# A change to a kernel

A Trainium2 kernel in Tile for eight cores. Each change is traced through the code before it is run; then its result is given, and at the end why.

## The inputs

From the reference program:

~~~python
D_MODEL = 1024
BATCH = 1
SEQ = 1024
DEPTH = 2
DEC_BATCH = 1
DEC_SEQ = 512
PAST_LEN = 128
N_META = 16
HEAD_DIM = 64
BLOCK = 128
WINDOW = 128
ROPE_THETA = 10000.0
EPS = 1e-6
NEG_INF = -1e30
A_WIDTH = D_MODEL // 2
A_HEADS = A_WIDTH // HEAD_DIM
A_KV_HEADS = A_HEADS // 4
A_GROUP = A_HEADS // A_KV_HEADS
B_WIDTH = D_MODEL - A_WIDTH
B_VDIM = 2 * HEAD_DIM
B_HEADS = B_WIDTH // B_VDIM
MIX_WIDTH = A_WIDTH + B_WIDTH
A_Q = A_HEADS * HEAD_DIM
A_KV = A_KV_HEADS * HEAD_DIM
B_QK = 2 * B_HEADS * HEAD_DIM
IN_SIZES = (A_Q, A_KV, A_KV, A_WIDTH, B_QK, B_QK, B_WIDTH, B_WIDTH)
IN_WIDTH = A_Q + 2 * A_KV + A_WIDTH + 2 * B_QK + 2 * B_WIDTH
kernel_name = 'hymba_style_window_gqa_diff_attn_encoder'
_drawn_inputs = setup_float32
def setup_float32(seed: int = 0) -> dict:
    key = jax.random.key(0)
    ks = jax.random.split(key, 14)
    f32 = jnp.float32
    return {
        'x_prompt': jax.random.normal(ks[0], (BATCH, SEQ, D_MODEL), f32),
        'x_sample': jax.random.normal(ks[1], (DEC_BATCH, DEC_SEQ, D_MODEL), f32),
        'meta_tokens': jax.random.normal(ks[2], (N_META, D_MODEL), f32),
        'w_in': jax.random.normal(ks[3], (DEPTH, D_MODEL, IN_WIDTH), f32) * D_MODEL ** -0.5,
        'w_out': jax.random.normal(ks[4], (DEPTH, MIX_WIDTH, D_MODEL), f32) * MIX_WIDTH ** -0.5,
        'pre_norm_g': 1.0 + 0.02 * jax.random.normal(ks[5], (DEPTH, D_MODEL), f32),
        'post_norm_g': 1.0 + 0.02 * jax.random.normal(ks[6], (DEPTH, D_MODEL), f32),
        'sink_logits': 0.5 * jax.random.normal(ks[7], (DEPTH, A_HEADS), f32),
        'lambda_q1': 0.1 * jax.random.normal(ks[8], (DEPTH, HEAD_DIM), f32),
        'lambda_k1': 0.1 * jax.random.normal(ks[9], (DEPTH, HEAD_DIM), f32),
        'lambda_q2': 0.1 * jax.random.normal(ks[10], (DEPTH, HEAD_DIM), f32),
        'lambda_k2': 0.1 * jax.random.normal(ks[11], (DEPTH, HEAD_DIM), f32),
        'subln_g': 1.0 + 0.02 * jax.random.normal(ks[12], (DEPTH, B_VDIM), f32),
    }
def setup_float32(seed=0):
    import zlib
    import numpy as np
    out = dict(_drawn_inputs(seed))
    spreads = {}
    factors = {}
    for name, (base, spread) in spreads.items():
        noise = np.random.default_rng([zlib.crc32(name.encode()), seed]).standard_normal(out[name].shape)
        drawn = base * np.exp(spread * noise) if base else spread * noise
        out[name] = __import__('jax').numpy.asarray(drawn.astype(out[name].dtype))
    for name, factor in factors.items():
        out[name] = (out[name] * factor).astype(out[name].dtype)
    return out
def setup_inputs():
    return {k: jnp.asarray(v).astype(jnp.bfloat16) for k, v in setup_float32(0).items()}
~~~

## The kernel

This version passes the check below. Parts that the changes do not touch are left out, as marked.

~~~python
import math
import numpy as np
import ml_dtypes
import concourse.bass as bass
from concourse import mybir
F32 = mybir.dt.float32
BF = mybir.dt.bfloat16
ALU = mybir.AluOpType
ACTF = mybir.ActivationFunctionType
AX = mybir.AxisListType
NC8 = ("core_a", "core_b", "hbm")
GROUPS = [list(range(8))]
EPS = 1e-6
T = 196
# ... lines 15 to 49 left out
def kernel(tc, ins, outs):
    nc = tc.nc
    V, A, P, G = nc.vector, nc.scalar, nc.tensor, nc.gpsimd
    tab_d = nc.inline_tensor(_tables(), name="ropetab")
    cst_d = nc.inline_tensor(_consts(), name="constmat")
    FS = {"P": 128, "S": 68}
    T0 = {"P": 0, "S": 128}
    SC = 0.125
    def after(d, trig):
        tc.add_manual_dep(
            d.ins, trig.ins.name,
            mybir.DependencyInfo(mybir.DependencyClass.Sync, mybir.DependencyReason.DATA),
            reason="dma order")
    with tc.sbuf_pool(name="const", bufs=1) as cp, \
            tc.sbuf_pool(name="wts", bufs=1) as wp, \
            tc.sbuf_pool(name="act", bufs=1) as ap, \
            tc.sbuf_pool(name="dbl", bufs=2) as dp, \
            tc.psum_pool(name="ps", bufs=1) as pp:
        def big(name):
            return pp.tile([128, 2, 512], F32, name=name, tag="big", bufs=2)
        def acc(name, dt=F32):
            return pp.tile([128, 512 if dt == F32 else 1024], dt, name=name, tag="acc", bufs=3)
        def misc(name, dt=F32):
            return pp.tile([128, 512 if dt == F32 else 1024], dt, name=name, tag="misc", bufs=1)
        A.preload_act_table_set(LOADSETS)
        with tc.manual_schedule():
            xa = ap.tile([128, 1024], BF, name="xa", tag="xa")
            xb = ap.tile([68, 1024], BF, name="xb", tag="xb")
# ... lines 78 to 89 stand in the diff
            w_specs = {"kv": (512, 256), "bk": (1792, 512), "bv": (2304, 512), "aq": (0, 512), "bq": (1280, 512),
                       "ag": (768, 512), "bg": (2816, 512)}
            W = {}
            def load_w(l, nm):
                off, n = w_specs[nm]
                if nm in ("aq", "ag"):
                    W[nm[1], l] = wp.tile([128, 8, 1024], BF, name=f"w_{nm}{l}", tag=f"w_{nm}")
                if nm[1] in "qg":
                    lo = 512 * (nm[0] == "b")
                    t = W[nm[1], l][:, :, lo:lo + 512]
                else:
                    t = wp.tile([128, 8, n], BF, name=f"w_{nm}{l}", tag=f"w_{nm}")
                src = w_in[l].rearrange("(k p) c -> p k c", p=128)
                W[nm, l] = t
                return [nc.sync.dma_start(out=t[:, :, :], in_=src[:, :, off:off + n])]
            def load_wout(l):
                t = wp.tile([128, 8, 1024], BF, name=f"w_out{l}", tag="w_out")
                W["out", l] = t
                src = w_out[l].rearrange("(k p) c -> p k c", p=128)
# ... lines 109 to 117 stand in the diff
            nc.gpsimd.dma_start(out=sinkt[:], in_=ins["sink_logits"].rearrange("l o -> (l o)").partition_broadcast(128))
            lamv = cp.tile([128, 4, 128], BF, name="lamv")
            for i, nm in enumerate(("lambda_q1", "lambda_k1", "lambda_q2", "lambda_k2")):
                nc.gpsimd.dma_start(out=lamv[:, i, :], in_=ins[nm].rearrange("l d -> (l d)").partition_broadcast(128))
            pgb = cp.tile([128, 1024], BF, name="pgb")
            nc.gpsimd.dma_start(out=pgb[:], in_=ins["post_norm_g"][1].partition_broadcast(128))
            epst = cp.tile([128, 2], F32, name="epst")
            V.memset(epst[:, 0:1], EPS)
            V.memset(epst[:, 1:2], 1.0)
            vm = cp.tile([128, 2], F32, name="vm")
            V.tensor_copy(vm[:], cst[:, 640:642])
            vec = cp.tile([128, 34], F32, name="vec")
            def vectors(r0, r1):
                pv = misc(f"pvec{r0}", BF)
                n = r1 - r0
                P.transpose(pv[:, 0:n], (vrow2 if r0 else vrow)[:], ident[0:n, 0:n])
                V.tensor_copy(vec[:, r0:r1], pv[:, 0:r1 - r0])
            vectors(0, 16)
            def pre_g(l, c):
                return vec[:, 8 * l + c:8 * l + c + 1]
            def post_g(l, c):
                return vec[:, 16 + 8 * l + c:16 + 8 * l + c + 1]
# ... lines 140 to 154 left out
            PAs = {s: ap.tile([128, FS[s] // 16 if s == "P" else 4, 3, 128], BF, name=f"PA{s}") for s in "PS"}
# ... lines 156 to 160 left out
            xT, hT, sq = {}, {}, {}
            def newT(d, nm, s, l, bufs=2):
                d[s] = dp.tile([128, 8, FS[s]], BF, name=f"{nm}{s}{l}", tag=f"{nm}{s}", bufs=bufs)
                return d[s]
            for s, x, n in (("S", xb, 68), ("P", xa, 128)):
                F = FS[s]
                newT(xT, "xT", s, 0), newT(hT, "hT", s, 0), newT(sq, "sq", s, 0, 1)
                pt = acc(f"ptx{s}", BF)
# ... lines 169 to 171 left out
                g_b = vec[:, 0:8].unsqueeze(2).to_broadcast([128, 8, F])
                A.activation(sq[s][:], ptv, ACTF.Square)
                V.tensor_tensor(hT[s][:], ptv, g_b, ALU.mult)
                V.tensor_copy(xT[s][:], ptv)
            def rsqrt(out, in_, n, nparts=128, tmp=None):
                t = out if tmp is None else tmp
                A.activation(t, in_, ACTF.Ln, bias=epst[0:nparts, 0:1], scale=1.0 / n)
                A.activation(out, t, ACTF.Exp, scale=-0.5)
            sublns = cp.tile([128, 2], F32, name="sublns")
            lam_init = [0.8 - 0.6 * math.exp(-0.3 * l) for l in range(2)]
            nlam = cp.tile([128, 2], F32, name="nlam")
            es = cp.tile([128, 2], F32, name="es")
            def small_vectors():
                vectors(16, 34)
                for l in range(2):
                    V.tensor_scalar(sublns[:, l:l + 1], vec[:, 32 + l:33 + l], 1.0 - lam_init[l], None, ALU.mult)
                lprod = cp.tile([128, 2, 2, 64], F32, name="lprod")
                V.tensor_tensor(lprod[:].rearrange("p a l d -> p a (l d)"), lamv[:, 0::2, :], lamv[:, 1::2, :], ALU.mult)
                lsum = cp.tile([128, 2, 2], F32, name="lsum")
                V.tensor_reduce(lsum[:].rearrange("p a l -> p (a l)"), lprod[:].rearrange("p a l d -> p (a l) d"), AX.X, ALU.add)
                A.activation(lsum[:], lsum[:], ACTF.Exp)
                V.tensor_tensor(nlam[:], lsum[:, 1, :], lsum[:, 0, :], ALU.subtract)
                for l in range(2):
                    V.tensor_scalar(nlam[:, l:l + 1], nlam[:, l:l + 1], -lam_init[l], None, ALU.add)
# ... lines 196 to 202 stand in the diff
                    for c in range(8):
                        P.matmul(pss[:, 0:F], ones, sq[s][:, c, :], start=(c == 0), stop=(c == 7))
                    if s == "P":
                        for c in range(8):
                            P.matmul(pss[:, F:F + 1], sq[s][:, c, :], ones[:, 0:1], start=(c == 0), stop=(c == 7))
                    n = F + (s == "P")
                    r = dp.tile([128, n], F32, name=f"rstd{s}{l}", tag=f"rstd{s}", bufs=1)
                    rsqrt(r[:], pss[:, 0:n], 1024)
                    rstd[s] = r[:, 0:F]
                    rtk[s] = r[:, F:n]
                    c2 = dp.tile([128, 2, F], BF, name=f"cs{s}{l}", tag=f"cs{s}", bufs=1)
                    V.tensor_tensor(c2[:], tab[:, :, T0[s]:T0[s] + F], rstd[s].unsqueeze(1).to_broadcast([128, 2, F]), ALU.mult)
                    cs[s] = c2
                def proj(out, w, n, s):
                    F = FS[s]
                    for k in range(8):
                        for i in range(n):
                            P.matmul(out[:, i * F:(i + 1) * F], w[:, k, 128 * i:128 * i + 128], hT[s][:, k, :],
                                         start=(k == 0 and i == 0), stop=(k == 7), skip_group_check=True)
                    return out[:, 0:n * F].rearrange("p (i t) -> p i t", t=F)
                def rope(src, n, outf, s, name):
                    F = FS[s]
                    raw = dp.tile([128, 4, F], BF, name=name + "raw", tag="raw" + s)
                    A.activation(raw[:, 0:n, :], src, ACTF.Copy)
                    def fin():
                        t1 = dp.tile([128, 4, F], BF, name=name + "t1", tag="t1" + s)
                        t2 = dp.tile([128, 4, F], BF, name=name + "t2", tag="t2" + s)
                        pr = acc(f"{name}rot")
                        prv = pr[:, 0:n * F].rearrange("p (b t) -> p b t", t=F)
                        P.matmul(prv, rot, raw[:, 0:n, :], start=True, stop=True)
                        V.tensor_tensor(t1[:, 0:n, :], raw[:, 0:n, :], cs[s][:, 0, :].unsqueeze(1).to_broadcast([128, n, F]), ALU.mult)
                        V.tensor_tensor(t2[:, 0:n, :], prv, cs[s][:, 1, :].unsqueeze(1).to_broadcast([128, n, F]), ALU.mult)
                        return outf(t1, t2)
                    return fin
                sndk, sndq, sbv, sav, K, rv, rav, ra, rb = {}, {}, {}, {}, {}, {}, {}, {}, {}
                for s in "SP":
                    F = FS[s]
                    sndk[s] = dp.tile([128, 8, F], BF, name=f"sndk{s}{l}", tag=f"sndk{s}", bufs=1)
                    sndq[s] = dp.tile([128, 8, F], BF, name=f"sndq{s}{l}", tag=f"sndq{s}", bufs=1)
                    K[s] = dp.tile([128, 8, F], BF, name=f"K{s}{l}", tag=f"K{s}", bufs=1)
                    ra[s] = dp.tile([F, 8, 64], BF, name=f"ra{s}{l}", tag=f"ra{s}", bufs=1)
                    rb[s] = dp.tile([F, 8, 128], BF, name=f"rb{s}{l}", tag=f"rb{s}", bufs=1)
                F = FS["S"]
                sbv = dp.tile([128, 8, F], BF, name=f"sbv{l}", tag="sbv", bufs=1)
                sav = dp.tile([64, 8, F], BF, name=f"sav{l}", tag="sav", bufs=1)
                rbv = dp.tile([128, 8, F], BF, name=f"rbv{l}", tag="rbv", bufs=1)
                rav = dp.tile([64, 8, F], BF, name=f"rav{l}", tag="rav", bufs=1)
                rvP = dp.tile([128, 8, 194], BF, name=f"rvP{l}", tag="rvP", bufs=1)
                shared = [K["S"][:], K["P"][:], rbv[:], rav[:], rvP[:], ra["S"][:], ra["P"][:], rb["S"][:], rb["P"][:]]
                shared += [Q[h, s][64 * (h == "B"):64 * (h == "B") + 64] for h in "AB" for s in "PS"]
                with tc.collective(replica_groups=GROUPS, shared_outs=shared, sems=15 if l == 0 else 13) as cc:
                    nsem = [0]
                    def a2a(dst, src, pat="R p S f -> S p R f"):
                        sem = cc.sems[nsem[0]]
                        nsem[0] += 1
# ... lines 258 to 268 stand in the diff
                            V.tensor_tensor(akc[:], t1[:, 0, :], t2[:, 0, :], ALU.add)
                            V.tensor_copy(sndk[s][0:64, 0:4, :], akc[0:64, :].unsqueeze(1).to_broadcast([64, 4, F]))
                            V.tensor_copy(sndk[s][0:64, 4:8, :], akc[64:128, :].unsqueeze(1).to_broadcast([64, 4, F]))
                            if s == "S":
                                avc = dp.tile([128, F], BF, name=f"avc{l}", tag="avc", bufs=1)
                                V.tensor_tensor(avc[:], t[:, 1, :], rstd[s], ALU.mult)
                                V.tensor_copy(sav[:, 0:4, :], avc[0:64, :].unsqueeze(1).to_broadcast([64, 4, F]))
                                V.tensor_copy(sav[:, 4:8, :], avc[64:128, :].unsqueeze(1).to_broadcast([64, 4, F]))
# ... lines 277 to 293 stand in the diff
                                done["q" + str(h), s] = V.tensor_tensor(sndq[s][64 * h:64 * h + 64, e::2, :], t1[r], t2[r], ALU.add)
                            r = slice(64 * h, 64 * h + 64)
                            a2a(Q["AB"[h], s][r], sndq[s][r])
                        return rope(t, 4, out_q, s, f"q{h}{s}{l}")
                    def stage_v(s):
                        t = big(f"pv{s}{l}")
                        F = FS[s]
                        if s == "S":
                            tv = proj(t[:, 0, :], W["bv", l], 4, s)
                        else:
                            for k in range(8):
                                P.matmul(t[:, 1, 0:128], hT[s][:, k, :], W["kv", l][:, k, 128:256], start=(k == 0), stop=(k == 7))
                            for k in range(8):
                                P.matmul(t[:, 0, :], hT[s][:, k, :], W["bv", l][:, k, :], start=(k == 0), stop=(k == 7))
                        def fin():
                            if s == "S":
                                V.tensor_tensor(sbv[:, 0::2, :], tv, rstd[s].unsqueeze(1).to_broadcast([128, 4, F]), ALU.mult)
                                done["v", s] = V.tensor_copy(sbv[:, 1::2, :], sbv[:, 0::2, :])
                                a2a(rbv[:], sbv[:])
                                return
                            sv = sndv[:].rearrange("p (a b) f -> p a b f", b=4)
                            avt = t[:, 1, 0:128].rearrange("p (a d) -> p a d", d=64).unsqueeze(2).to_broadcast([128, 2, 4, 64])
                            A.activation(sv[:, :, :, 129:193], avt, ACTF.Copy, scale=rtk[s])
                            bvt = t[:, 0, :].rearrange("p (a d) -> p a d", d=128)
                            V.tensor_scalar(sndv[:, 0::2, 0:128], bvt, rtk[s], None, ALU.mult)
                            done["v", s] = V.tensor_copy(sndv[:, 1::2, 0:128], sndv[:, 0::2, 0:128])
                            a2a(rvP[:], sndv[:])
                        return fin
                    gate = {}
                    def stage_gate(s, h):
# ... lines 324 to 348 stand in the diff
                            for i in range(n):
                                c = slice(128 * (j0 + i), 128 * (j0 + i) + 128)
                                P.transpose(ptv[:, i, 0:128], rvx[:, c], ident)
                                P.transpose(ptv[:, i, 128:192], rax[:, c], ident[0:64, 0:64])
                            if j0 == 0:
                                A.activation(VBs[:, 0:4, 0:128], ptv[:, :, 0:128], ACTF.Copy)
                                V.tensor_copy(VAs[:, 0:4, 0:64], ptv[:, :, 128:192])
                            else:
                                for i in range(2):
                                    V.tensor_scalar(VBs[:, 4 + i, 0:128], ptv[:, 0, 0:128], vm[:, i:i + 1], None, ALU.mult)
                                    V.tensor_scalar(VAs[:, 4 + i, 0:64], ptv[:, 0, 128:192], vm[:, i:i + 1], None, ALU.mult)
                    NB = {"P": 8, "S": 4}
                    def ksrc(s, j):
                        if j == NB[s]:
                            return Kx[:, 512:640]
                        return K["P"][:, j, :] if s == "P" else Kx[:, 128 * j:128 * j + 128]
                    def vsrc(h, s, j):
                        t = VAs if h == "A" else VBs
                        if j == NB[s]:
                            return t[:, 4 + (s == "S"), :]
                        if s == "S":
                            return t[:, j, :]
                        return rvP[:, j, 129:194] if h == "A" else rvP[:, j, 0:129]
# ... lines 372 to 386 left out
                    def send_o(s, half):
                        dst = (ra if half == "A" else rb)[s]
                        return a2a(dst[0:128 if s == "P" else 64], so[half, s][:])
                    def steps_A(s):
                        nb = NB[s]
                        ro = 0 if s == "P" else 8
                        so["A", s] = dp.tile([128 if s == "P" else 64, 8, 64], BF, name=f"soA{s}{l}", tag=f"soA{s}", bufs=1)
# ... lines 394 to 470 left out
                    def pipeline(steps, extra={}):
                        for i in range(len(steps) + 2):
                            if i < len(steps):
                                steps[i][0]()
                            if i in extra:
                                extra[i]()
                            if i >= 2:
                                steps[i - 2][1]()
                    def step_metas():
                        groups = []
                        def scores():
                            ms = misc("ms")
                            col = 0
                            for h, w in (("B", 129), ("A", 65)):
                                for s in "PS":
                                    c0 = 64 + 2 * (s == "S")
# ... lines 487 to 517 left out
                    og = {}
                    ow = {}
                    def owner_diff(s):
                        n = FS[s] if (l == 0 or s == "P") else 64
                        b = rb[s]
                        dd = dp.tile([128, 4, 128], F32, name=f"dd{l}{s}", tag="dd", bufs=1)
                        V.scalar_tensor_tensor(dd[0:n], b[0:n, 1::2, :], nlam[0:n, l:l + 1], b[0:n, 0::2, :], ALU.mult, ALU.add)
                        dsq = dp.tile([128, 4, 128], F32, name=f"dsq{l}{s}", tag="dsq", bufs=1)
                        A.activation(dsq[0:n], dd[0:n], ACTF.Square)
                        dss = dp.tile([128, 4], F32, name=f"dss{l}{s}", tag="dss")
                        V.tensor_reduce(dss[0:n], dsq[0:n], AX.X, ALU.add)
                        rsqrt(dss[0:n], dss[0:n], 128, n)
                        dn = dp.tile([128, 4, 128], BF, name=f"dn{l}{s}", tag="dn")
                        V.tensor_tensor(dn[0:n], dd[0:n], dss[0:n].unsqueeze(2).to_broadcast([n, 4, 128]), ALU.mult)
                        ow[s] = dn
                    def owner_T(s):
                        n = FS[s] if (l == 0 or s == "P") else 64
                        og[s] = dp.tile([128, 8, FS[s]], BF, name=f"og{s}{l}", tag=f"og{s}", bufs=1)
                        pt = misc(f"pt{s}{l}", BF)
                        ptv = pt[:].rearrange("p (c t) -> p c t", t=128)
                        a2 = ra[s][0:n].rearrange("p r d -> p (r d)")
                        for c in range(4):
                            P.transpose(ptv[:, c, 0:n], a2[:, 128 * c:128 * c + 128], ident[0:n, 0:n])
                        for c in range(4):
                            P.transpose(ptv[:, 4 + c, 0:n], ow[s][0:n, c, :], ident[0:n, 0:n])
# ... lines 543 to 585 stand in the diff
                        ys[s] = ap.tile([n, 1024], BF, name="y" + s)
                        t = big(f"py{s}")
                        for k in range(8):
                            for h in range(2):
                                P.matmul(t[0:n, h, :], og[s][:, k, 0:n], wo[:, k, 512 * h:512 * h + 512], start=(k == 0), stop=(k == 7))
                        jk = dp.tile([128, 1024], BF, name=f"jk{s}", tag="pb", bufs=3)
                        yss = dp.tile([128, 1], F32, name=f"yss{s}", tag="yss")
                        tv = t[0:n].rearrange("p a b -> p (a b)")
                        A.activation(jk[0:n], tv, ACTF.Square, accum_out=yss[0:n])
                        rsqrt(yss[0:n], yss[0:n], 1024, n)
# ... lines 596 to 609 stand in the diff
                        def go():
                            g = f(*args)
# ... lines 612 to 647 stand in the diff
                        fP = out0("P")
                    else:
                        prenorm("S")
# ... lines 651 to 669 stand in the diff
            with tc.collective(replica_groups=GROUPS, shared_outs=[ea[:], eb[:]], sems=2) as cc:
                inc = cc.remote_dma_broadcast_einops(eb[:], ys["S"][:], remote_sem=cc.sems[1], repeat="R p f -> S p R f")
                cc.wait_inc(cc.sems[1], inc, acquire=[eb[:]])
                inc = cc.remote_dma_broadcast_einops(ea[:], ys["P"][:], remote_sem=cc.sems[0], repeat="R p f -> S p R f")
                cc.wait_inc(cc.sems[0], inc, acquire=[ea[:]])
            nc.scalar.dma_start(out=outs[1][0].rearrange("(r p) d -> p r d", p=64), in_=eb[:])
            nc.sync.dma_start(out=outs[0][0].rearrange("(r p) d -> p r d", p=128), in_=ea[:])
~~~

## The check

Each version is built for the chip and then run in the instruction-level simulator with its race detector on. The run must end, and the outputs must be finite and agree with the reference within bounds. A version can fail by a data race, a semaphore race, a deadlock, NaN or inf, wrong values, a read of memory that it has not written, or a refusal by the build. The simulator fills memory that was never written with NaN and refuses most reads of bytes that still belong to an earlier tile. Tile gives a tile its slot at its first write; tiles of one tag take their slots in the order in which the code first writes them, while other ready work may be reordered; a deadlock over slots is found when the kernel is built.

## Change 1, to the kernel above

~~~diff
--- before.py
+++ after.py
@@ -78,12 +78,15 @@
             cst = cp.tile([128, 642], BF, name="cst")
             vrow = cp.tile([16, 128], BF, name="vrow")
             vrow2 = cp.tile([18, 128], BF, name="vrow2")
-            nc.scalar.dma_start(out=vrow[:], in_=ins["pre_norm_g"].rearrange("l (c p) -> (l c) p", p=128))
+            pid = nc.scalar.partition_id()
+            tab = cp.tile([128, 2, T], F32, name="tab")
+            nc.scalar.dma_start(out=tab[:], in_=tab_d[bass.ds(pid, 1), :, :, :].rearrange("o p a t -> (o p) a t"))
             nc.sync.dma_start(out=xb[0:64, :], in_=ins["x_sample"][0])
-            nc.scalar.dma_start(out=cst[:], in_=cst_d[:, :])
+            nc.sync.dma_start(out=cst[:], in_=cst_d[:, :])
+            nc.sync.dma_start(out=xa[:], in_=ins["x_prompt"][0])
             nc.gpsimd.dma_start(out=xb[64:66, :], in_=ins["meta_tokens"][:, :])
             nc.gpsimd.dma_start(out=xb[66:68, :], in_=ins["meta_tokens"][:, :])
-            nc.sync.dma_start(out=xa[:], in_=ins["x_prompt"][0])
+            nc.gpsimd.dma_start(out=vrow[:], in_=ins["pre_norm_g"].rearrange("l (c p) -> (l c) p", p=128))
             masks = cst[:, 384:640].rearrange("p (d t) -> p d t", t=128)
             ident, rot, ones = cst[:, 0:128], cst[:, 128:256], cst[:, 256:384]
             w_in, w_out = ins["w_in"], ins["w_out"]
@@ -109,9 +112,6 @@
                 return [nc.sync.dma_start(out=t[:, :, 512 * h:512 * h + 512], in_=src[:, :, 512 * h:512 * h + 512]) for h in range(2)]
             for nm in ("kv", "bk", "aq", "bq", "bv"):
                 load_w(0, nm)
-            pid = nc.scalar.partition_id()
-            tab = cp.tile([128, 2, T], F32, name="tab")
-            nc.scalar.dma_start(out=tab[:], in_=tab_d[bass.ds(pid, 1), :, :, :].rearrange("o p a t -> (o p) a t"))
             nc.gpsimd.dma_start(out=vrow2[0:16, :], in_=ins["post_norm_g"].rearrange("l (c p) -> (l c) p", p=128))
             nc.gpsimd.dma_start(out=vrow2[16:18, :], in_=ins["subln_g"][:, :])
             sinkt = cp.tile([128, 2], BF, name="sinkt")
@@ -196,7 +196,7 @@
                 A.activation(es[:], sinkt[:], ACTF.Exp)
             for l in range(2):
                 if l == 0:
-                    rstd, cs, rtk = {}, {}, {}
+                    rstd, cs, rtk, ys = {}, {}, {}, {}
                 def prenorm(s, l=l):
                     F = FS[s]
                     pss = misc(f"pss{s}{l}")
@@ -258,11 +258,9 @@
                         inc = cc.remote_dma_broadcast_einops(dst, src, remote_sem=sem, rearrange=pat)
                         cc.wait_inc(sem, inc, acquire=[dst])
                         return cc.last_trigger
-                    tk = {}
                     done = {}
                     def stage_kv(s):
-                        tk[s] = big(f"pk{s}{l}")
-                        t = proj(tk[s][:, 0, :], W["kv", l], 2 if s == "S" else 1, s)
+                        t = proj(big(f"pkv{s}{l}")[:, 0, :], W["kv", l], 2 if s == "S" else 1, s)
                         F = FS[s]
                         def out_ak(t1, t2):
                             akc = dp.tile([128, F], BF, name=f"akc{s}{l}", tag=f"akc{s}", bufs=1)
@@ -277,17 +275,15 @@
                                 a2a(rav[:], sav[:])
                         return rope(t[:, 0:1, :], 1, out_ak, s, f"ak{s}{l}")
                     def stage_bk(s):
-                        t = proj(tk[s][:, 1, :], W["bk", l], 4, s)
+                        t = proj(big(f"pbk{s}{l}")[:, 0, :], W["bk", l], 4, s)
                         def out_bk(t1, t2):
                             V.tensor_tensor(sndk[s][64:128, 0::2, :], t1[0:64], t2[0:64], ALU.add)
                             done["k", s] = V.tensor_tensor(sndk[s][64:128, 1::2, :], t1[64:128], t2[64:128], ALU.add)
                             a2a(K[s][:], sndk[s][:])
                         return rope(t, 4, out_bk, s, f"bk{s}{l}")
                     def stage_q(s, h):
-                        if h == 0:
-                            tk[s] = big(f"pq{s}{l}")
                         nm = "aq" if h == 0 else "bq"
-                        t = proj(tk[s][:, h, :], W[nm, l], 4, s)
+                        t = proj(big(f"pq{h}{s}{l}")[:, 0, :], W[nm, l], 4, s)
                         def out_q(t1, t2):
                             for e in range(2):
                                 r = slice(64 * e, 64 * e + 64)
@@ -324,25 +320,30 @@
                         F = FS[s]
                         if h == 0:
                             gate[s] = dp.tile([128, 8, F], BF, name=f"gate{s}{l}", tag=f"gate{s}", bufs=1)
-                            tk["g" + s] = big(f"pg{s}{l}")
-                        t = proj(tk["g" + s][:, h, :], W["ag" if h == 0 else "bg", l], 4, s)
+                        t = proj(big(f"pg{h}{s}{l}")[:, 0, :], W["ag" if h == 0 else "bg", l], 4, s)
                         F = FS[s]
-                        z = dp.tile([128, 4, F], BF, name=f"z{s}{l}{h}", tag="z" + s)
-                        e = dp.tile([128, 4, F], F32, name=f"e{s}{l}{h}", tag="e" + s, bufs=1)
-                        V.tensor_tensor(z[:], t, rstd[s].unsqueeze(1).to_broadcast([128, 4, F]), ALU.mult)
-                        V.tensor_scalar(e[:], z[:], -40.0, None, ALU.max)
-                        A.activation(e[:], e[:], ACTF.Exp, scale=-1.0)
-                        A.activation(e[:], e[:], ACTF.Ln, bias=epst[:, 1:2])
-                        sg = dp.tile([128, 4, F], BF, name=f"sg{s}{l}{h}", tag="sg" + s)
-                        A.activation(sg[:], e[:], ACTF.Exp, scale=-1.0)
-                        return lambda: V.tensor_tensor(gate[s][:, 4 * h:4 * h + 4, :], sg[:], z[:], ALU.mult)
+                        def fin():
+                            z = dp.tile([128, 4, F], BF, name=f"z{s}{l}{h}", tag="z" + s)
+                            e = dp.tile([128, 4, F], F32, name=f"e{s}{l}{h}", tag="e" + s, bufs=1)
+                            V.tensor_tensor(z[:], t, rstd[s].unsqueeze(1).to_broadcast([128, 4, F]), ALU.mult)
+                            V.tensor_scalar(e[:], z[:], -40.0, None, ALU.max)
+                            A.activation(e[:], e[:], ACTF.Exp, scale=-1.0)
+                            A.activation(e[:], e[:], ACTF.Ln, bias=epst[:, 1:2])
+                            sg = dp.tile([128, 4, F], BF, name=f"sg{s}{l}{h}", tag="sg" + s)
+                            A.activation(sg[:], e[:], ACTF.Exp, scale=-1.0)
+                            def fin2():
+                                V.tensor_tensor(gate[s][:, 4 * h:4 * h + 4, :], sg[:], z[:], ALU.mult)
+                            return fin2
+                        return fin
                     Kx = ap.tile([128, 640], BF, name=f"Kx{l}", tag="Kx")
                     rvx = ap.tile([128, 640], BF, name=f"rvx{l}", tag="rvx")
                     rax = ap.tile([64, 640], BF, name=f"rax{l}", tag="rax")
+                    def unpack(dst, src, n):
+                        V.tensor_copy(dst[:, 0:512].rearrange("p (r t) -> p r t", t=64), src[0:n, :, 0:64])
+                        V.tensor_copy(dst[:, 512:640].rearrange("p (r t) -> p r t", t=16), src[0:n, :, 52:68])
                     def operands_S():
-                        for dst, src, n in ((Kx, K["S"], 128), (rax, rav, 64), (rvx, rbv, 128)):
-                            V.tensor_copy(dst[:, 0:512].rearrange("p (r t) -> p r t", t=64), src[0:n, :, 0:64])
-                            V.tensor_copy(dst[:, 512:640].rearrange("p (r t) -> p r t", t=16), src[0:n, :, 52:68])
+                        unpack(rax, rav, 64)
+                        unpack(rvx, rbv, 128)
                         for j0, n in ((0, 4), (4, 1)):
                             pt = acc(f"pvt{l}{j0}", BF)
                             ptv = pt[:].rearrange("p (c t) -> p c t", t=256)
@@ -543,43 +544,45 @@
                         V.tensor_tensor(og[s][:, 0:4, 0:n], ptv[:, 0:4, 0:n], gate[s][:, 0:4, 0:n], ALU.mult)
                         V.scalar_tensor_tensor(og[s][:, 4:8, 0:n], ptv[:, 4:8, 0:n], sublns[:, l:l + 1], gate[s][:, 4:8, 0:n], ALU.mult, ALU.mult)
                     def out0(s):
-                        F = FS[s]
-                        wo = W["out", 0]
-                        t = big(f"po{s}")
-                        tv = t[:, :, 0:4 * F].rearrange("p a (b t) -> p a b t", t=F)
-                        sq2 = dp.tile([128, 8, F], BF, name=f"sqo{s}", tag=f"sq{s}", bufs=1)
-                        pog = dp.tile([128, 8, F], BF, name=f"pog{s}", tag=f"pog{s}", bufs=1)
-                        for c in range(8):
-                            for k in range(8):
-                                P.matmul(tv[:, c // 4, c % 4, :], wo[:, k, 128 * c:128 * c + 128], og[s][:, k, :], start=(k == 0), stop=(k == 7))
-                            A.activation(pog[:, c, :], tv[:, c // 4, c % 4, :], ACTF.Copy, scale=post_g(0, c))
-                            if c % 2:
-                                A.activation(sq2[:, c - 1:c + 1, :], tv[:, c // 4, c % 4 - 1:c % 4 + 1, :], ACTF.Square)
-                        xo, x1 = xT[s], newT(xT, "xT", s, 1)
+                        F = FS[s] if l == 0 else 64
+                        wo = W["out", l]
+                        sq2 = dp.tile([128, 8, F], BF, name=f"sqo{s}{l}", tag=f"sq{s}", bufs=1)
+                        pog = dp.tile([128, 8, F], BF, name=f"pog{s}{l}", tag=f"pog{s}", bufs=1)
+                        for c0 in range(0, 8, 2):
+                            t = acc(f"po{s}{l}{c0}")
+                            tv = t[:, 0:2 * F].rearrange("p (b t) -> p b t", t=F)
+                            for c in range(c0, c0 + 2):
+                                for k in range(8):
+                                    P.matmul(tv[:, c - c0, :], wo[:, k, 128 * c:128 * c + 128], og[s][:, k, 0:F], start=(k == 0), stop=(k == 7))
+                            A.activation(sq2[:, c0:c0 + 2, :], tv, ACTF.Square)
+                            for c in range(c0, c0 + 2):
+                                A.activation(pog[:, c, :], tv[:, c - c0, :], ACTF.Copy, scale=post_g(l, c))
                         def fin1():
-                            pso = misc(f"pso{s}")
+                            pso = misc(f"pso{s}{l}")
                             for c in range(8):
                                 P.matmul(pso[:, 0:F], ones, sq2[:, c, :], start=(c == 0), stop=(c == 7))
-                            rs2f = dp.tile([128, F], F32, name=f"rs2f{s}", tag=f"rs2f{s}", bufs=1)
-                            rs2 = dp.tile([128, F], BF, name=f"rs2{s}", tag=f"rs2{s}", bufs=1)
+                            rs2f = dp.tile([128, F], F32, name=f"rs2f{s}{l}", tag=f"rs2f{s}", bufs=1)
+                            rs2 = dp.tile([128, F], BF, name=f"rs2{s}{l}", tag=f"rs2{s}", bufs=1)
                             rsqrt(rs2[:], pso[:, 0:F], 1024, tmp=rs2f[:])
-                            newT(hT, "hT", s, 1), newT(sq, "sq", s, 1, 1)
+                            xo, x1 = xT[s], newT(xT, "xT", s, l + 1)
+                            if l == 0:
+                                newT(hT, "hT", s, 1), newT(sq, "sq", s, 1, 1)
                             for h in range(2):
                                 cs4 = slice(4 * h, 4 * h + 4)
                                 V.tensor_tensor(pog[:, cs4, :], pog[:, cs4, :], rs2[:].unsqueeze(1).to_broadcast([128, 4, F]), ALU.mult)
-                                V.tensor_tensor(x1[:, cs4, :], pog[:, cs4, :], xo[:, cs4, :], ALU.add)
-                                A.activation(sq[s][:, cs4, :], x1[:, cs4, :], ACTF.Square)
-                                for c in range(4 * h, 4 * h + 4):
-                                    V.tensor_scalar(hT[s][:, c, :], x1[:, c, :], pre_g(1, c), None, ALU.mult)
+                                V.tensor_tensor(x1[:, cs4, 0:F], pog[:, cs4, :], xo[:, cs4, 0:F], ALU.add)
+                                if l == 0:
+                                    A.activation(sq[s][:, cs4, :], x1[:, cs4, :], ACTF.Square)
+                                    for c in range(4 * h, 4 * h + 4):
+                                        V.tensor_scalar(hT[s][:, c, :], x1[:, c, :], pre_g(1, c), None, ALU.mult)
                         return fin1
-                    x1s, ys = {}, {}
-                    def x1_tokens(s):
+                    x1s = {}
+                    def to_tokens(dst, s):
                         n = 128 if s == "P" else 64
-                        x1s[s] = ap.tile([n, 1024], BF, name="x1" + s, tag="xa" if s == "P" else "xb")
                         pt = acc("x1t" + s, BF)
                         for c in range(8):
                             P.transpose(pt[0:n, 128 * c:128 * c + 128], xT[s][:, c, 0:n], ident)
-                        A.activation(x1s[s][:], pt[0:n, :], ACTF.Copy)
+                        A.activation(dst[:], pt[0:n, :], ACTF.Copy)
                     def out1(s):
                         n = 128 if s == "P" else 64
                         wo = W["out", 1]
@@ -596,14 +599,11 @@
                         yn = dp.tile([128, 1024], BF, name=f"yn{s}", tag="yn", bufs=1)
                         V.scalar_tensor_tensor(yn[0:n], tv, yss[0:n], pgb[0:n], ALU.mult, ALU.mult)
                         V.tensor_tensor(ys[s][:], yn[0:n], x1s[s][:], ALU.add)
-                    def run(items, flush=True):
-                        pend = None
-                        for it in items:
-                            f = it()
-                            if pend:
-                                pend()
-                            pend = f
-                        pend()
+                    def run(items):
+                        pend = []
+                        for it in list(items) + [None] * 3:
+                            new = [it()] if it else []
+                            pend = [f for f in [g() for g in pend] if callable(f)] + new
                     def k_(f, *a):
                         return lambda: f(*a)
                     def with_loads(f, args, key, *loads):
@@ -612,36 +612,39 @@
                             def h():
                                 r = g()
                                 for nm in loads:
-                                    for d in (load_wout(0) if nm == "out" else load_w(l, nm)):
+                                    for d in (load_wout(l) if nm == "out" else load_w(l, nm)):
                                         after(d, done[key])
                                 return r
                             return h
                         return go
+                    def smalls():
+                        g = stage_q("S", 1)
+                        def h():
+                            r = g()
+                            small_vectors()
+                            return r
+                        return h
                     attn = steps_A("S") + steps_B("S")
                     if l == 0:
                         prenorm("S"), prenorm("P")
                         run([k_(stage_kv, "S"), k_(stage_kv, "P"), k_(stage_bk, "S"),
                              with_loads(stage_bk, ("P",), ("k", "P"), "ag"), k_(stage_q, "S", 0),
-                             with_loads(stage_q, ("P", 0), ("q0", "P"), "bg"), k_(stage_q, "S", 1), k_(stage_q, "P", 1),
+                             with_loads(stage_q, ("P", 0), ("q0", "P"), "bg"), smalls, k_(stage_q, "P", 1),
                              k_(stage_v, "S"), with_loads(stage_v, ("P",), ("v", "P"), "out"),
-                             k_(stage_gate, "S", 0), k_(stage_gate, "P", 0), k_(stage_gate, "S", 1)])
-                        small_vectors()
+                             k_(stage_gate, "S", 0), k_(stage_gate, "P", 0)])
                         def loads1():
                             for nm in ("kv", "bk", "aq"):
                                 after(load_w(1, nm)[0], done["oB", "S"])
-                        def loads2():
-                            for nm in ("bq", "bv"):
-                                after(load_w(1, nm)[0], done["oB", "P"])
-                        operands_S()
+                        unpack(Kx, K["S"], 128)
                         attn += steps_A("P") + step_metas() + steps_B("P")
-                        pipeline(attn, {13: loads1, 21: lambda: owner_diff("S")})
-                        loads2()
-                        g = stage_gate("P", 1)
-                        owner_T("S")
+                        pipeline(attn, {1: operands_S, 10: loads1, 21: lambda: owner_diff("S")})
+                        for nm in ("bq", "bv"):
+                            after(load_w(1, nm)[0], done["oB", "P"])
+                        run([k_(stage_gate, "S", 1), k_(stage_gate, "P", 1)])
                         for nm in ("ag", "bg"):
                             load_w(1, nm)
+                        owner_T("S")
                         fS = out0("S")
-                        g()
                         owner_diff("P")
                         fS()
                         owner_T("P")
@@ -651,19 +654,21 @@
                         fP()
                         run([k_(stage_kv, "S"), k_(stage_bk, "S"), k_(stage_q, "S", 0), k_(stage_q, "S", 1), k_(stage_v, "S")])
                         prenorm("P")
-                        run([k_(stage_kv, "P"), k_(stage_bk, "P"), k_(stage_q, "P", 0), k_(stage_q, "P", 1), k_(stage_v, "P"),
-                             k_(stage_gate, "S", 0), k_(stage_gate, "S", 1)])
-                        for d in load_wout(1):
-                            after(d, done["v", "P"])
-                        x1_tokens("S"), x1_tokens("P")
-                        operands_S()
+                        run([k_(stage_kv, "P"), k_(stage_bk, "P"), k_(stage_q, "P", 0), k_(stage_q, "P", 1),
+                             with_loads(stage_v, ("P",), ("v", "P"), "out"), k_(stage_gate, "S", 0), k_(stage_gate, "S", 1)])
+                        x1s["P"] = ap.tile([128, 1024], BF, name="x1P", tag="xa")
+                        to_tokens(x1s["P"], "P")
+                        unpack(Kx, K["S"], 128)
                         attn += steps_A("P") + steps_B("P")
-                        pipeline(attn, {19: lambda: owner_diff("S")})
+                        pipeline(attn, {1: operands_S, 19: lambda: owner_diff("S")})
                         run([k_(stage_gate, "P", 0), k_(stage_gate, "P", 1)])
                         owner_T("S")
-                        out1("S")
+                        fS = out0("S")
                         owner_diff("P")
+                        fS()
                         owner_T("P")
+                        ys["S"] = ap.tile([64, 1024], BF, name="yS", tag="xb")
+                        to_tokens(ys["S"], "S")
                         out1("P")
             ea = wp.tile([128, 8, 1024], BF, name="ea", tag="w_aq")
             eb = wp.tile([64, 8, 1024], BF, name="eb", tag="w_ag")
~~~

### Trace

1. Hunks in order.
 - 78/109: `vrow`, `cst`, `xa`, `tab` loads change queue or order; `pid` and `tab` move up.
 - 196: `ys` joins the dicts made at `l == 0`.
 - 258/277: `tk` is removed; each projection takes its own `big` tile (2 slots), half 0.
 - 324: the gate tail moves into `fin`, and its last product into `fin2`; `unpack` is split out, and `Kx` leaves `operands_S`.
 - 543: `out0` serves both layers, using `acc` tiles by pairs of chunks; `fin1` now uses `l`; `to_tokens` replaces `x1_tokens`.
 - 596: `run` becomes a pipeline that calls returned callables again.
 - 612: `load_wout(l)`, `smalls`, new extras 1 and 10, the second gates run after attention.
 - 651: layer 1 uses `out0("S")`, loads `out` through `with_loads`, writes `ys["S"]` by `to_tokens`.

2. Loads. `tab` is [128, 2, T], written by the scalar queue from `tab_d[bass.ds(pid, 1), ...]`, with `pid` taken from `nc.scalar` just before. `vrow` is written by gpsimd before `vectors(0, 16)` reads it. `cst` is written on sync before `ident` is read. Each is a plain copy into a tile, and Tile's tracking makes the reader wait. Closed by the unchanged destinations.

3. `big`. Does any projection hold its slot past the next two? `rope` copies `src` into `raw` at once, so `pkv`, `pbk` and `pq` are released inside their own stage. For `stage_v("S")`, `stage_v("P")`, gate S0, gate P0: trip of vP takes the second slot and then calls vS's `fin`; gate S0 takes vS's slot, whose readers are already traced; gate P0 takes vP's slot after `fin` of vP ran in the gate S0 trip. Two slots suffice.

4. `run`. Trip i calls item i, then every pending function of earlier trips: `[g() for g in pend]`. A gate is item at i, `fin` at i+1, `fin2` at i+2. `list(items) + [None] * 3` leaves three flush trips, so the last gate's `fin` and `fin2` both run. `out_bk`, `out_ak` and `out_q` return None and drop out through `callable(f)`. `smalls` returns `h`, which calls the q fin and then `small_vectors()`. That writes `vec[:, 16:34]`, `sublns` and `nlam` before the first `post_g` use. Closed.

5. `load_wout(l)` in `with_loads`. Layer 0 loads W["out", 0], layer 1 W["out", 1], because the helper runs within the iteration that made it. Tag `w_out` has one slot; the layer-0 readers, the `out0` matmuls, are all traced before layer 1's load. Closed.

6. `out0` banks. An `acc` tile is 512 fp32, one bank. For P, `tv` covers 256 columns, chunk c0 at 0..127 and c0+1 at 128..255. The Trainium skill's PSUM page says `first_mm` clears the written bits of the whole bank but leaves data alone. Chunk c0 has finished its k = 7 before chunk c0+1 starts, so nothing accumulates across that clear. Safe.

7. `l` inside `fin1`. Question: which value does it see? `out0(s)` is nested in `kernel`, and `l` is `kernel`'s loop variable; `out0` takes no `l=l` default, as `prenorm(s, l=l)` does. The body of `out0` evaluates `l` at the call, but `fin1` evaluates it when `fin1` is called. The old `fin1` had only constants (`newT(hT, "hT", s, 1)`, `pre_g(1, c)`), so a late call did not matter.
 - S, layer 0: `fS = out0("S")` ... `fS()` both stand under `if l == 0`, so l = 0.
 - P, layer 0: `fP = out0("P")` is the last line of that branch. `fP()` stands after `else:` and `prenorm("S")`, hence in the second iteration, with l = 1.
 - S, layer 1: `fS = out0("S")`, `fS()` with l = 1 throughout, as meant.

8. Following `fP()` with l = 1. `F` is a local of the `out0` call and stays 128. `newT(xT, "xT", s, l + 1)` makes `xTP2` and rebinds `xT["P"]`; the residual is written there, so the residual itself is right. `if l == 0:` is false, so `newT(hT, "hT", s, 1), newT(sq, "sq", s, 1, 1)` is skipped, and so is the later block that fills `sq[s]` and `hT[s]`. So `hT["P"]` is still the layer-0 tile `hTP0` and `sq["P"]` still `sqP0`.

9. What reads those next? After the S projections comes `prenorm("P")`: `P.matmul(pss[:, 0:F], ones, sq[s][:, c, :], ...)`, so it reads `sqP0`. The slot for `sqP0` has tag `sqP` with `bufs=1` (`newT(sq, "sq", s, 0, 1)`). But `out0("P")` in layer 0 already made `sq2 = dp.tile(..., name=f"sqo{s}{l}", tag=f"sq{s}", bufs=1)`, i.e. `sqoP0` on the same single slot. In the old code `sq["P"]` was rebound to `sqP1` before this read, so the three tiles came in succession.

10. Slot order. Tile releases a tile after all its accessors, and the accessors of `sqP0` now include `prenorm("P")` of layer 1. So the first write of `sqoP0`, `A.activation(sq2[:, c0:c0 + 2, :], tv, ACTF.Square)` with c0 = 0, needs the slot that `sqP0` gives up only after that matmul.

11. Could the matmul move ahead of it? It writes `pss = misc("pssP1")`, tag `misc`, one slot. `pso = misc(f"pso{s}{l}")` from `fP()` comes before `pssP1` in the code, and tiles of one tag are first written in code order. `psoP1` is first written by `P.matmul(pso[:, 0:F], ones, sq2[:, c, :], ...)`, which needs `sqoP0` written. So: `sqoP0` waits for `sqP0`'s release, the release waits for the `pssP1` matmuls, those wait for the `psoP1` matmuls, and those need `sqoP0`. The cycle holds even if other ready work is reordered, and `manual_schedule` keeps the code order anyway.

12. If the slot were somehow granted, the read would meet `sqoP0`'s bytes under an earlier tile's name, and the layer-1 P projections would use layer 0's `hTP0`, giving wrong values. Both rank behind the slot cycle, which needs no data to appear.

13. Layer-1 `out0("S")`: F = 64, `sqoS1` takes tag `sqS` after `sqS1`, whose last reader is `prenorm("S")`, already traced. `fin1` writes `x1[:, cs4, 0:64]`; `to_tokens` reads `xT[s][:, c, 0:64]`. `ys["S"]` is [64, 1024] on tag `xb`, whose early reader is long past. Closed.

14. Extras `1: operands_S` and `10: loads1`. `loads1` needs `done["oB", "S"]` set by step 10; the setting line and the step counts lie in lines left out, so nothing is claimed. `unpack(Kx, ...)` runs before the pipeline, ahead of the score reads.

15. Weighing. Most of the diff closes. The one certain fault is the late-bound `l` in `fin1`: the layer-0 `fP()` runs at l = 1, skips the new `hT`/`sq` tiles, and leaves `prenorm("P")` reading `sqP0` after `sqoP0` was to take its only slot. The first sign should be a deadlock over the `sqP` slot when the kernel is built; a stale read or wrong values are the lesser alternatives.

Verdict before the run: it deadlocks (chance of passing: 3 in 100).

### Result

The version deadlocked.

~~~text
concourse.bass_interp.DeadlockException: Deadlock detected!
Tile sqoP0_1383 (needed by I-1402, InstActivation from kernel.py::557) is waiting for a slot of tag 'sqP' of pool 'dbl' (bufs=1); all of that tag's slots are held by sqP0_200.
Tile poP06_1445 (needed by I-1446, InstMatmult from kernel.py::556) is waiting for a slot of tag 'acc' of pool 'ps' (bufs=3); all of that tag's slots are held by poP00_1385, poP02_1405, poP04_1425.
If the tiles on a line above must be live at the same time, raise bufs= for their tag or give some of them another tag.
Core 0, ins I-1403, InstActivation from kernel.py::559 deadlocked waiting for instruction I-1402, InstActivation from kernel.py::557 to start in instruction I-1403
Core 0, ins I-1404, InstActivation from kernel.py::559 deadlocked waiting for instruction I-1403, InstActivation from kernel.py::559 to start in instruction I-1404
Core 0, ins I-1404, InstActivation from kernel.py::559 deadlocked waiting for instruction I-1402, InstActivation from kernel.py::557 to start in instruction I-1404
Core 0, ins I-1422, InstActivation from kernel.py::557 deadlocked waiting for instruction I-1404, InstActivation from kernel.py::559 to start in instruction I-1422
Core 0, ins I-1424, InstActivation from kernel.py::559 deadlocked waiting for instruction I-1423, InstActivation from kernel.py::559 to start in instruction I-1424
Core 0, ins I-1442, InstActivation from kernel.py::557 deadlocked waiting for instruction I-1424, InstActivation from kernel.py::559 to start in instruction I-1442
Core 0, ins I-1444, InstActivation from kernel.py::559 deadlocked waiting 
~~~

## Trying a fix

Step 7 found it: `fP()` runs `fin1` with l = 1. Steps 8 to 11 give the wait printed: `sqoP0_1383`, needed by I-1402, waits for tag `sqP` (bufs=1), held by `sqP0_200`. `out0` must keep its own layer; the `acc` line follows.

~~~diff
--- before.py
+++ after.py
@@ -544,5 +544,5 @@
                         V.tensor_tensor(og[s][:, 0:4, 0:n], ptv[:, 0:4, 0:n], gate[s][:, 0:4, 0:n], ALU.mult)
                         V.scalar_tensor_tensor(og[s][:, 4:8, 0:n], ptv[:, 4:8, 0:n], sublns[:, l:l + 1], gate[s][:, 4:8, 0:n], ALU.mult, ALU.mult)
-                    def out0(s):
+                    def out0(s, l=l):
                         F = FS[s] if l == 0 else 64
                         wo = W["out", l]
~~~

The default is taken when the loop defines `out0`, so `fin1` of `fP` sees 0, makes `hTP1` and `sqP1`, and `prenorm("P")` reads those. `sqP0`'s readers then all precede `sqoP0`, and the four `acc` tiles drain in turn. No tile or byte is added. What remains is a fault that the deadlock hid: the left-out attention steps beside the moved extras, or the values of the layer-1 `out0("S")` path. Both look unlikely. Chance of passing: 88 in 100.

The patched version passed the check.

The patched version passed, so the default argument cures the fault: `fin1` takes its layer from its own `out0` call. The patched version was not run on a chip. The patch gives up no part of the change and adds no wait of its own. The forecast's "No tile or byte is added" is false for tiles: `hTP1` and `sqP1` join the failing version, on slots already reserved. Its "reads those" is false for `hTP1`: `prenorm("P")` reads only `sqP1`, and the P projections read `hTP1`. Its remark on "the left-out attention steps" rested on lines not shown.

## Why change 1 failed

Python reads a closure's free variable when the closure is called, while a default argument is bound when the function is defined. The code places `fP()` in the iteration after the one that made it. Tile keeps a one-slot tag's tile until its last accessor, so a later read through a name that is not rebound keeps the old tile in its slot. Before the change, `fin1` used the constant 1 and always rebound `hT` and `sq`.

On a chip. The build stops while the instructions are being ordered, so no program exists and nothing reaches a chip.

The trace in hindsight. The forecast was right, by the real cause: step 7 decided it and steps 8 to 11 carried it to the slot.

Step 3 has one false part: "so `pkv`, `pbk` and `pq` are released inside their own stage". For S, `out_ak` reads `t[:, 1, :]` in the deferred call, so in layer 0 `pkvS0` lives into the `stage_kv("P")` trip. Two slots still suffice, because that call is traced before `stage_bk("S")` takes a slot.

Step 11's "`manual_schedule` keeps the code order anyway" was a guess; its `misc` argument holds without it. It missed the `acc` queue that the message shows. Step 14 left the extras open on lines left out; the patched version passes with both in place. Step 12's wrong values were never run; they share the cause, so the patch removes them too.

To carry over. When a deferred closure starts to use a loop variable that used to be a constant, check in which iteration each call of it falls, and which tile names it then fails to rebind before later reads. Such a read gets the old tile, and where a newer tile needs the same slot first it can close a deadlock.
